# A change to a kernel

A Trainium2 kernel in raw Bass. Each change is traced through the code before it is run; then its result is given, and at the end why.

## The inputs

From the reference program:

~~~python
D_MODEL = 2048
BATCH = 1
SEQ = 256
DEPTH = 1
PLE_DIM = 256
N_HEADS = 16
HEAD_DIM = 128
D_ATTN = N_HEADS * HEAD_DIM
D_RNN = ((4 * D_MODEL // 3 + 255) // 256) * 256
N_RNN_BLOCKS = 16
RNN_BLOCK = D_RNN // N_RNN_BLOCKS
CONV_WIDTH = 4
LRU_C = 8.0
D_FF = ((8 * D_MODEL + 3 * 256 - 1) // (3 * 256)) * 256
Q_BLOCK = 128
EPS = 1e-6
IN_WIDTHS = (D_RNN, D_RNN, D_ATTN, D_ATTN, D_ATTN, D_MODEL, D_MODEL)
D_IN = sum(IN_WIDTHS)
IN_SPLIT_POINTS = tuple(int(v) for v in np.cumsum(IN_WIDTHS)[:-1])
DEPTH_2 = 2
D_MIX = D_MODEL
A_HEADS = 4
A_HEAD_DIM = 128
A_QK_HALF = A_HEAD_DIM // 2
D_A = A_HEADS * A_HEAD_DIM
B_HEADS = 8
B_HEAD_DIM = 128
D_B = B_HEADS * B_HEAD_DIM
DILATED_PATTERNS = ((128, 1), (512, 4), (2048, 16))
D_C = D_MIX - D_A - D_B
CONV_WIDTH_2 = 31
BLOCK = 128
N_BUCKETS = 32
MAX_DISTANCE = 2048
N_ATTN_HEADS = A_HEADS + B_HEADS
ALPHA = (2 * DEPTH_2) ** 0.25
BETA = (8 * DEPTH_2) ** -0.25
EPS_2 = 1e-5
D_IN_2 = sum(IN_SIZES)
def setup_inputs(seed=0):
    out = dict(first_inputs(seed))
    for name, value in second_inputs(seed + 1).items():
        if name != "x":
            out[name + "_2"] = value
    return out
def setup_inputs(seed=0):
    import zlib
    import numpy as np
    out = dict(_drawn_inputs(seed))
    spreads = {}
    factors = {'g_mix': 5.259,
     'b_rg_a': 8.0,
     'b_rg_x': 8.0,
     'q_gain': 8.0,
     'k_gain': 8.0,
     'g_ffn': 4.262,
     'g_ple': 27.907,
     'diff_lambda_2': 6.755,
     'diff_head_gain_2': 43.367,
     'conv_b_2': 8.0,
     'conv_ln_g_2': 41.856,
     'conv_ln_b_2': 38.124}
    for name, (base, spread) in spreads.items():
        noise = np.random.default_rng([zlib.crc32(name.encode()), seed]).standard_normal(out[name].shape)
        drawn = base * np.exp(spread * noise) if base else spread * noise
        out[name] = __import__('jax').numpy.asarray(drawn.astype(out[name].dtype))
    for name, factor in factors.items():
        out[name] = (out[name] * factor).astype(out[name].dtype)
    return out
~~~

## The kernel

This version passes the check below. Parts that the changes do not touch are left out, as marked.

~~~python
import numpy as np
from contextlib import ExitStack
from collections import namedtuple
import concourse.bass as bass
from concourse import mybir
STOP = None
P = 128
T = 256
NB = T // P
D = 2048
DC = D // P
RNN = 2816
RC = RNN // P
# ... lines 14 to 18 left out
TAPS2 = 31
COLS = 256
SLOTS = 4
UK = 4
NBUCK = 32
HEADS2 = 12
CONVC = 4
EPS = 1e-6
EPS2 = 1e-5
ALPHA = 4.0 ** 0.25
# ... lines 29 to 53 left out
    after = np.tril(np.ones((P, P), np.float32), -1)
    ones = np.ones((P, P), np.float32)
    flip = np.ascontiguousarray(eye[:, ::-1])
    before = np.triu(np.ones((P, P), np.float32), 1)
# ... lines 58 to 62 left out
    add = np.zeros((HEADS2, 384), np.float32)
# ... lines 64 to 67 left out
class Counts:
    def __init__(self, eng, who, turns, real):
        self.eng, self.who, self.turns, self.real = eng, who, turns, real
        self.n, self.per, self.var, self.first, self.loops = {}, {}, None, 0, 0
    def add(self, key, m=1):
        self.n[key] = self.n.get(key, 0) + m
    def value(self, key, extra=0, div=1, mul=1):
        n = self.n.get(key, 0) + extra
        if self.var is None:
            return mul * (n // div)
        k = self.per.get(key, 0)
        if k == 0:
            return mul * (n // div)
        assert k % div == 0 or not self.real
        k //= div
        c = mul * (n // div - self.first * k)
        v = self.var * (mul * k) if mul * k != 1 else self.var
        return v + c if c >= 0 else v - (-c)
    def next(self, key, m=1, mul=1):
        self.add(key, m)
        return self.value(key, mul=mul)
    def loop(self, first, last, body):
# ... lines 90 to 97 left out
        self.first = first
# ... lines 99 to 103 left out
        assert not self.real or met == {k: self.per.get(k, 0) for k in met}, (name, met, self.per)
        self.turns[name] = met
# ... lines 106 to 116 stand in the diff
def each_unit(K):
    return {0: [min(UK, K - k) // 2 for k in range(0, K, UK)]}
# ... lines 119 to 129 left out
def program(nc, A, turns, real):
# ... lines 131 to 136 left out
    with ctx:
        def sb(name, shape, dt=fp):
            return ctx.enter_context(nc.sbuf_tensor(name, shape, dt))
        RAW = sb("RAW", [P, SLOTS, UK, COLS])
        WH = sb("WH", [P, SLOTS, UK, COLS], fr)
        WL = sb("WL", [P, SLOTS, UK, COLS], fr)
        XRES = sb("XRES", [P, DC, T])
        XH = sb("XH", [P, DC, 2 * T], fr)
        with nc.sbuf_tensor("YH", [P, RC, 2 * T], fr) as YH:
            pass
        AL = sb("AL", [P, 2 * RC * T])
        MIX = sb("MIX", [P, DC, T])
        F = sb("F", [P, RC * T])
        RT = sb("RT", [P, 16 * T])
        G = sb("G", [P, 2, 2, T])
        TT = sb("TT", [P, 2, 2, T])
        MATS = sb("MATS", [P, 4 * P])
        VEC = sb("VEC", [P, VEC_TILES * P])
        DER = sb("DER", [P, 128])
        PG = ctx.enter_context(nc.psum_tensor("PG", [P, 4, 512], fp))
        PX = ctx.enter_context(nc.psum_tensor("PX", [P, 4, 512], fp))
        strip_dram = nc.dram_tensor("bias_strip", [HEADS2, 384], fp).ap()
        IDENT, AFTER, ONES, FLIP = (MATS[:, P * i:P * i + P] for i in range(4))
        Fv = F[:, :]
        XC = F[:, :].rearrange("p (c t) -> p c t", t=T)
        RTc = RT[:, :].rearrange("p (c t) -> p c t", t=T)
        Gf = G[:, :, :, :].rearrange("p a b t -> p a (b t)")
        Tf = TT[:, :, :, :].rearrange("p a b t -> p a (b t)")
        def vec(name, i=0, m=1):
            at = VEC_AT[name] + i
            return VEC[:, at:at + m] if isinstance(at, int) else VEC[:, bass.ds(at, m)]
        EPS_AP, EPS2_AP = EPS, EPS2
        VEC_DMAS = sum(1 + (at % P + rows - 1) // P for at, rows in
                       ((VEC_AT[n], r) for n, r in VEC_ROWS))
        TP_STRIP, TP_P, TP_OUT = DC // 2 + 3, DC // 2 + 2, DC // 2 + 3
# ... lines 172 to 177 stand in the diff
        QR = F[:, 0:1024].rearrange("p (a n) -> p a n", a=2)
        SQ2 = F[:, 1024:2048].rearrange("p (a n) -> p a n", a=2)
        V = F[:, 2048:2560].rearrange("p (a n) -> p a n", a=4)
        L = F[:, 2560:3328].rearrange("p (a n) -> p a n", a=2)
        SP = F[:, 3328:4096].rearrange("p (a n) -> p a n", a=2)
# ... lines 183 to 188 stand in the diff
        SG = F[:, 1024:1536]
        SQa = F[:, 1536:2048]
        HCW = 32 + T
        HC = MIX[:, 0:5, :].rearrange("p c t -> p (c t)")[:, 0:CONVC * HCW].rearrange("p (c t) -> p c t", t=HCW)
        CA = MIX[:, 6:10, :]
        SC = MIX[:, 10:14, :]
        SC_SQ = MIX[:, 0:CONVC, :]
        PN = MIX[:, 14:16, :].rearrange("p c t -> p (c t)")
        RR = F[:, 0:T]
        ACC = F[:, 512:1024]
# ... lines 199 to 204 stand in the diff
        MIXf = MIX[:, :, :].rearrange("p c t -> p (c t)")
# ... lines 206 to 216 left out
        def seq(w, K, col, X, width=2, base=0):
            return [Group(w, K, col + COLS * j, COLS * width, X, base) for j in range(width)]
        phases = []
# ... lines 220 to 235 left out
        at = 0
        for h, K in enumerate(FF_PARTS):
# ... lines 238 to 247 left out
        for l in range(2):
            w2, wp, wo = wv(A["w_in_2"][l]), wv(A["conv_pw_2"][l]), wv(A["w_out_2"][l])
# ... lines 250 to 253 left out
            phases.append(Phase(f"conf{l}", 1, [Group(w2, DC, c, 0, XH) for c in cb], each_unit(DC)))
            phases.append(Phase(f"dil{l}", 4, [Group(w2, DC, B0 + 1024 * o, COLS, XH) for o in range(4)]))
# ... lines 256 to 264 stand in the diff
            names = [p.name for p in phases]
            phases = phases[:names.index(STOP) + 1]
        NAMES = ["raw0", "raw1", "raw2", "raw3",
# ... lines 268 to 286 left out
                 "chain",
# ... lines 288 to 293 stand in the diff
                 "bd",
# ... lines 295 to 303 left out
        def pair(X, i):
            return X[:, 2 * i:2 * i + 2, :] if isinstance(i, int) else X[:, bass.ds(2 * i, 2), :]
        def hi2(X, i, base=0):
# ... lines 307 to 309 left out
        def lo2(X, i, base=0):
# ... lines 311 to 340 left out
        def _(pool):
# ... lines 342 to 357 left out
            for h in range(HEADS2):
# ... lines 359 to 364 stand in the diff
            _c[i % 8] += 32 * len(pieces)
            strip_due.append(_c[i % 8])
        @block.scalar
        def _(act):
            c = Counts(act, "act", turns, real)
            def done(ins):
                ins.then_inc(s.achain, 1)
                act.wait_ge(s.achain, c.next("achain"))
# ... lines 373 to 375 left out
                    act.wait_ge(raw_sems[u % SLOTS], c.value("unit", SLOTS, div=SLOTS, mul=16))
# ... lines 377 to 381 left out
            def evacuated():
                act.wait_ge(s.evac, c.next("evac"))
            def from_dve():
                act.wait_ge(s.dve, c.next("dve"))
# ... lines 386 to 489 left out
            def post_rnn_out(i, j):
                evacuated()
                from_dve()
                nc.scalar.activation(hi2(XH, 2 * i + j), pair(MIX, 2 * i + j), ACT.Copy).then_inc(s.act, 1)
                act.wait_ge(s.act, c.next("act"))
            def post_fold(n):
                evacuated()
                from_dve()
                nc.scalar.activation(two(SQP), pair(XRES, n), ACT.Square).then_inc(s.act, 1)
                act.wait_ge(s.act, c.next("act"))
                split_pair(YH, n)
# ... lines 501 to 508 stand in the diff
                inverse_rms(Gf[:, 0, 0:T], Gf[:, 0, T:2 * T], PX[:, 0, 0:T], D, EPS)
                for q in range(DC // 2):
                    from_dve()
                    nc.scalar.activation(hi2(XH, q), TT[:, q % 2, :, :], ACT.Copy).then_inc(s.act, 1)
                    act.wait_ge(s.act, c.next("act"))
            def fold():
                act.wait_ge(s.ss, c.next("ss"))
                inverse_rms(MSQ, RR, PX[:, 0, 0:T], D, EPS)
            def tables():
                act.wait_ge(s.op, OPS_MIX)
                act.dma_start(MIXf[0:NBUCK, 3072:3072 + HEADS2], A["rel_bias_2"]).then_inc(s.tab, 16)
                act.dma_start(MIXf[0:NBUCK, 3100:3484], A["c_onehot"]).then_inc(s.tab, 16)
# ... lines 521 to 523 left out
            def p_high():
                act.wait_ge(s.tp, TP_P)
                nc.scalar.activation(hi2(YH, 0, base=DC), two(PX[:, 1, :]), ACT.Copy).then_inc(s.act, 1)
                act.wait_ge(s.act, c.next("act"))
            def post_gu(i, j, h):
                evacuated()
                first = h == 0 and isinstance(i, int) and i == 0
# ... lines 531 to 557 left out
            def soft(n):
                for x in range(n):
                    from_dve()
                    for b, (lo, up) in enumerate(((0, P), (P, 3 * P))):
                        last = nc.scalar.activation(S4[:, x, lo:up], S4[:, x, lo:up], ACT.Exp,
                                                    bias=der(D_RED + 2 * x + b),
# ... lines 564 to 566 left out
            def silu_gate():
                evacuated()
                nc.scalar.activation(Tf[:, 0, :], g(), ACT.Tanh, scale=0.5).then_inc(s.act, 1)
                act.wait_ge(s.act, c.next("act"))
            def diff_squares():
                from_dve()
                nc.scalar.activation(SQa, OA, ACT.Square).then_inc(s.sq, 1)
# ... lines 574 to 581 stand in the diff
                act.wait_ge(s.act, c.next("act"))
            def dil_out(i):
                from_dve()
                nc.scalar.activation(hi2(YH, i, base=4), two(OA), ACT.Copy).then_inc(s.act, 1)
                act.wait_ge(s.act, c.next("act"))
            def post_diffa(i, j):
                if j == 0:
# ... lines 589 to 591 left out
                    nc.scalar.activation(SC_SQ, CA, ACT.Square).then_inc(s.sq, 1)
                    act.wait_ge(s.sq, c.next("sq"))
                elif j == 1:
                    evacuated()
                    act.wait_ge(s.sumsq, c.next("sumsq"))
                    inverse_rms(PN[:, 0:T], PN[:, T:2 * T], PX[:, 1, 0:T], 512, EPS2)
                elif j == 2:
                    evacuated()
                    soft(4)
                else:
                    silu_gate()
                    from_dve()
                    nc.scalar.activation(SC_SQ, CA, ACT.Tanh, scale=0.5).then_inc(s.act, 1)
# ... lines 605 to 628 left out
            def tail():
                diff_squares()
                diff_out(1)
            def post_dil(i, j):
# ... lines 633 to 637 left out
                elif j == 2:
# ... lines 639 to 651 stand in the diff
                        ch = 2 * q + e
                        last = nc.scalar.activation(XRES[:, ch, :], TT[:, q % 2, e, :], ACT.Identity,
                                                    bias=vec("ln_b_2", 16 * l + ch))
                    if l == 0:
                        done(last)
                        nc.scalar.activation(hi2(XH, q), pair(XRES, q), ACT.Copy).then_inc(s.act, 1)
                        act.wait_ge(s.act, c.next("act"))
                    else:
                        last.then_inc(s.final, 1)
                        act.wait_ge(s.final, c.next("final"))
# ... lines 662 to 697 left out
            def post(name):
                return {
# ... lines 700 to 706 left out
                    "gu0": lambda i, j: post_gu(i, j, 0), "gu1": lambda i, j: post_gu(i, j, 1),
# ... lines 708 to 718 stand in the diff
                    continue
                fn, J = post(ph.name), len(ph.body)
                for j, grp in enumerate(ph.body):
# ... lines 722 to 728 stand in the diff
                        fn(i - 1, J - 1) if j == 0 else fn(i, j - 1)
                c.loop(1, ph.n, turn)
                pending = [lambda fn=fn, n=ph.n, J=J: fn(n - 1, J - 1)]
# ... lines 732 to 734 left out
        def _(dve):
            c = Counts(dve, "dve", turns, real)
            V_ = nc.vector
            def done(ins):
                ins.then_inc(s.chain, 1)
                dve.wait_ge(s.chain, c.next("chain"))
            def split(grp):
                for k, nk in grp.units():
                    u = c.n.get("unit", 0)
                    dve.wait_ge(s.hi, c.value("unit", 1))
                    V_.tensor_tensor(WL[:, u % SLOTS, 0:nk, :], RAW[:, u % SLOTS, 0:nk, :],
                                     WH[:, u % SLOTS, 0:nk, :].bitcast(fp), ALU.subtract).then_inc(s.lo, 1)
                    c.add("unit")
            def from_act(m=1):
# ... lines 749 to 755 stand in the diff
                c.add("group")
                dve.wait_ge(s.evac, c.value("group"))
                return Gf[:, par, :]
            def two(ap):
                return ap.rearrange("p (c t) -> p c t", t=T)
            def low(X, i, src, base=0):
# ... lines 762 to 769 stand in the diff
            def a_q(grp, i):
# ... lines 771 to 775 left out
            def a_v(grp, i):
                evacuate(grp)
                from_act()
                V_.scalar_tensor_tensor(QR[:, 1, :], QR[:, 1, :], vec("k_gain"), SQ2[:, 1, :], ALU.mult, ALU.mult)\
                    .then_inc(s.ready, 1)
# ... lines 781 to 898 left out
            def accumulate(n, src):
                if isinstance(n, int) and n == 0:
                    done(V_.tensor_copy(two(ACC), src))
                elif isinstance(n, int) and n == DC // 2 - 1:
                    V_.tensor_tensor(two(ACC), two(ACC), src, ALU.add).then_inc(s.ready, 1)
                    dve.wait_ge(s.ready, c.next("ready"))
                else:
                    done(V_.tensor_tensor(two(ACC), two(ACC), src, ALU.add))
# ... lines 907 to 910 left out
            def post_fold(grp, n, scale, gain):
                x = evacuate(grp)
                m = pair(XRES, n)
                V_.scalar_tensor_tensor(m, two(x), scale, m, ALU.mult, ALU.add).then_inc(s.dve, 1)
# ... lines 915 to 918 left out
                from_act()
# ... lines 920 to 933 stand in the diff
                                                      vec(gain, 2 * q + e), Gf[:, 0, T:2 * T], ALU.mult, ALU.mult)
                    ins.then_inc(s.dve, 1)
                    dve.wait_ge(s.dve, c.next("dve"))
                    if q:
                        low(XH, q - 1, TT[:, (q - 1) % 2, :, :])
                low(XH, DC // 2 - 1, TT[:, (DC // 2 - 1) % 2, :, :])
# ... lines 940 to 971 left out
            def post_ple(grp, i, j):
# ... lines 973 to 980 left out
                V_.scalar_tensor_tensor(m, TT[:, 1, :, :], 0.5, m, ALU.mult, ALU.add).then_inc(s.dve, 1)
                dve.wait_ge(s.dve, c.next("dve"))
                low(XH, n, m)
            def post_conf(grp, i, j, l):
# ... lines 985 to 989 left out
                elif j in (1, 3):
                    evacuate(grp)
# ... lines 992 to 1005 stand in the diff
                    for ch in range(CONVC):
                        row = (l * TAPS2) * CONVC + ch
                        at = tap * CONVC + row
                        off = tap + 2
                        src = HC[:, ch, off:off + T] if isinstance(tap, int) else \
                            HC[:, ch, bass.ds(off, T)]
                        if isinstance(tap, int) and tap == 0:
                            ins = V_.tensor_scalar(CA[:, ch, :], src, vec("conv_dw_2", at),
                                                   vec("conv_b_2", CONVC * l + ch), ALU.mult, ALU.add)
# ... lines 1015 to 1025 stand in the diff
                    ab = AB[:, h, :] if isinstance(h, int) else AB[:, bass.ds(h, 1), :].squeeze(1)
                    V_.scalar_tensor_tensor(S4[:, x, 0:P], PX[:, x, 0:P], scale, ab[:, P:2 * P], ALU.mult, ALU.add)
# ... lines 1028 to 1040 left out
            def gate(grp, tell=False):
# ... lines 1042 to 1044 left out
                if tell:
                    ins.then_inc(s.dve, 1)
                    dve.wait_ge(s.dve, c.next("dve"))
                transposed()
            def gated():
                dve.wait_ge(s.heads2, c.next("heads2"))
                V_.scalar_tensor_tensor(OA, PX[:, 3, :], 0.5, SG, ALU.mult, ALU.mult).then_inc(s.dve, 1)
                dve.wait_ge(s.dve, c.next("dve"))
            def diff_gated():
                dve.wait_ge(s.heads2, c.next("heads2"))
                V_.tensor_copy(OA, PX[:, 3, :]).then_inc(s.dve, 1)
# ... lines 1056 to 1062 stand in the diff
                low(YH, m, two(OA))
            def diff_softmax(m, l):
# ... lines 1065 to 1077 left out
            def post_dil(grp, i, j, l):
# ... lines 1079 to 1085 left out
                elif j == 2:
# ... lines 1087 to 1090 left out
                    for h in range(2):
                        for b, (lo, up) in enumerate(((0, P), (P, 3 * P))):
                            x = S4[:, h, lo:up]
                            ins = V_.tensor_scalar(x, x, der(D_RED + 16 + 2 * h + b), None, ALU.mult)
                    ins.then_inc(s.ready, 1)
# ... lines 1096 to 1103 stand in the diff
                    gated()
                    low(YH, 3, two(OA), base=4)
                    dve.wait_ge(s.sum, c.next("sum"))
                    done(V_.tensor_scalar(PN[:, T:2 * T], PX[:, 0, 0:T], -1.0 / 512, None, ALU.mult))
                    V_.tensor_tensor(CA, CA, PN[:, T:2 * T].unsqueeze(1).broadcast_to([P, CONVC, T]), ALU.add)\
                        .then_inc(s.dve, 1)
# ... lines 1110 to 1119 stand in the diff
                    done(ins)
                    for ch in range(CONVC):
                        ins = V_.tensor_scalar(CA[:, ch, :], CA[:, ch, :], vec("conv_ln_b_2", CONVC * l + ch), None,
# ... lines 1123 to 1154 left out
                else:
                    gate(grp)
# ... lines 1157 to 1179 stand in the diff
                        else:
# ... lines 1181 to 1188 stand in the diff
                    if l == 0:
                        low(XH, q, pair(XRES, q))
            for q in range(DC // 2):
                dve.wait_ge(s.tp, q + 1)
                V_.tensor_copy(pair(XRES, q), two(PG[:, q % 4, :])).then_inc(s.tpd, 1)
# ... lines 1194 to 1214 left out
            def post(name):
                return {
# ... lines 1217 to 1231 left out
                    "diffa0": lambda g_, i, j: post_diffa(g_, i, j, 0),
# ... lines 1233 to 1244 stand in the diff
                    continue
                fn, J, B = post(ph.name), len(ph.body), ph.body
                for j, grp in enumerate(B):
# ... lines 1248 to 1254 stand in the diff
                        fn(B[J - 1], i - 1, J - 1) if j == 0 else fn(B[j - 1], i, j - 1)
                c.loop(1, ph.n, turn)
                pending = [lambda fn=fn, B=B, n=ph.n, J=J: fn(B[J - 1], n - 1, J - 1)]
# ... lines 1258 to 1265 left out
        def _(pe):
# ... lines 1267 to 1275 stand in the diff
                    pe.wait_ge(s.lo, c.value("unit", 1))
                    if n < len(fresh) and fresh[n]:
                        pe.wait_ge(s.op, c.next("op", fresh[n]))
                    for kk in range(nk):
                        x = grp.X[:, grp.base + k0 + kk, :]
# ... lines 1281 to 1294 stand in the diff
                pe.wait_ge(s.sq, c.next("sq", m))
            def sum_features(bank, src, first, last):
                return mm(PX[:, bank, 0:src.shape[-1]], ONES, src, start=first, stop=last)
# ... lines 1298 to 1317 left out
            def heads_out(tell):
                ready()
                for h in range(2):
                    o = T * h
                    mm(PX[:, 3, o:o + T], V[:, 2 * h, :], W[:, h, 0:T], start=True, stop=False)
                    last = mm(PX[:, 3, o + P:o + T], V[:, 2 * h + 1, :], W[:, h, T:T + P], start=False, stop=True)
                last.then_inc(tell, 1)
# ... lines 1325 to 1355 left out
            def add_pair(src, q, bank, first, last):
                squares_in()
# ... lines 1358 to 1367 stand in the diff
                if j == 0:
# ... lines 1369 to 1440 left out
            def after_diffb(i, j):
# ... lines 1442 to 1445 left out
                elif j == 4:
                    evac_of_k()
                    pe.wait_ge(s.op, c.value("op", 2))
# ... lines 1449 to 1464 stand in the diff
                if q >= 4:
                    pe.wait_ge(s.tpd, q - 3)
                for e in range(2):
                    for b in range(NB):
                        at = T * e + P * b
                        src = D * b + P * (2 * q + e)
# ... lines 1471 to 1478 left out
            for q in range(DC // 2):
                ins = add_pair(MIX, q, 0, q == 0, q == DC // 2 - 1)
            ins.then_inc(s.ss, 1)
            pe.wait_ge(s.tpd, DC // 2 + 1)
            for ph in phases:
# ... lines 1484 to 1487 left out
                def turn(i):
# ... lines 1489 to 1495 stand in the diff
                c.loop(1, ph.n, turn)
# ... lines 1497 to 1511 left out
def kernel(**inputs):
# ... lines 1513 to 1517 left out
    for real in (False, True):
        nc = _bacc.Bacc("TRN2", target_bir_lowering=False, num_devices=1)
        arrays, A = {}, {}
        for name, a in data.items():
            arrays[f"in_{name}_dram"] = a
            A[name] = nc.dram_tensor(f"in_{name}_dram", a.shape, mybir.dt.from_np(a.dtype), kind="ExternalInput").ap()
        A["out"] = nc.dram_tensor("out_0_dram", (1, T, D), mybir.dt.float32, kind="ExternalOutput").ap()
# ... lines 1525 to 1527 left out
~~~

## The check

Each version is built for the chip and then run in the instruction-level simulator with its race detector on. The run must end, and the outputs must be finite and agree with the reference within bounds. A version can fail by a data race, a semaphore race, a deadlock, NaN or inf, wrong values, a read of memory that it has not written, or a refusal by the build. The simulator fills memory that was never written with NaN and refuses most reads of bytes that still belong to an earlier tile. The race detector takes semaphore waits and drains, with what follows from them, as order. Queue order serves between TensorE's matmuls and transposes, except in the row-tile case below; on another engine it does not order a compute instruction's write after an earlier compute instruction's read, whatever the distance. It also counts as data races, when nothing orders them, two engines on one PSUM bank and 32-partition quadrant, reads included; two matmuls from different row tiles of one tiling mode into one bank and quadrant; and two Pool instructions in which different Q7 cores both read or both write the same 16 partitions, the cores being counted from each operand's start partition. A wait on an engine's compute instruction covers its earlier compute instructions. Most reads of SBUF or PSUM bytes last written under another tensor's name are refused, padding included.

## Change 1, to the kernel above

~~~diff
--- before.py
+++ after.py
@@ -106,11 +106,12 @@
         for k, v in met.items():
             self.n[k] = start.get(k, 0) + v * (last - first)
 class Group:
-    def __init__(self, W, K, col, step, X, base=0, turn=0):
-        self.W, self.K, self.col, self.step, self.X, self.base, self.turn = W, K, col, step, X, base, turn
+    def __init__(self, W, K, col, step, X, base=0, part=None, opens=True, closes=True, ahead=0, seen=None):
+        self.W, self.K, self.col, self.step, self.X, self.base = W, K, col, step, X, base
+        self.part, self.opens, self.closes, self.ahead = part or slice(None), opens, closes, ahead
+        self.seen = seen or len(self.units())
     def units(self):
-        first = [(k, min(UK, self.K - k)) for k in range(0, self.K, UK)]
-        return first[self.turn:] + first[:self.turn]
+        return [(k, min(UK, self.K - k)) for k in range(0, self.K, UK)][self.part]
 class Phase:
     def __init__(self, name, n, body, fresh=None):
         self.name, self.n, self.body, self.fresh = name, n, body, fresh or {}
@@ -172,6 +173,8 @@
         TPD_STRIP = TPD_OUT = DC // 2 + 2
         OPS_MIX = DC // 2 + DC // 2 + RC // 2 + DC // 2
         GATES_FROM = 8 * 3 + 8 + 8
+        POOL_TAPS = 15
+        CB = RT[:, 12 * T:16 * T].rearrange("p (c t) -> p c t", t=T)
         D_HBA, D_HBX, D_SP, D_NSP, D_QG, D_HG, D_NLAM, D_RED = 0, 22, 44, 66, 88, 89, 91, 93
         def der(at, m=1):
             return DER[:, at:at + m]
@@ -183,6 +186,7 @@
         T1 = F[:, 4096:4864].rearrange("p (a n) -> p a n", a=2)
         W = F[:, 4864:5632].rearrange("p (a n) -> p a n", a=2)
         KEEP = RT[:, 1024:1408]
+        PT = (MIX[:, 5, :], F[:, 4608:4608 + T])
         S4 = F[:, 2560:4096].rearrange("p (a n) -> p a n", a=4)
         PTS = W
         OA = F[:, 4096:4608]
@@ -199,6 +203,9 @@
         SQP = F[:, 1024:1536]
         MSQ = F[:, 1536:1536 + T]
         NW = F[:, 1792:1792 + T]
+        ACC2 = F[:, 2048:2560]
+        PILOT = F[:, 2560:2560 + T]
+        SQ6 = F[:, 2816:2816 + 6 * T].rearrange("p (c t) -> p c t", t=T)
         BDS = AL[:, 0:8 * 1024].rearrange("p (s m n) -> p s m n", s=8, m=2)
         TA, TX, AA, TE = (AL[:, 8192 + 768 * q:8192 + 768 * q + 768].rearrange("p (c t) -> p c t", t=T)
                           for q in range(4))
@@ -256,9 +263,12 @@
             phases.append(Phase(f"diffa{l}", 1, diff[0]))
             q, k, v, g = diff[1]
             phases.append(Phase(f"diffb{l}", 1, [q, pw[0], k, pw[1], v, g], {1: [6]}))
-            phases.append(Phase(f"tail{l}", 0, []))
-            out = [Group(wo, DC, 0, 0, YH, turn=1), Group(wo, DC, COLS, 0, YH)]
-            phases.append(Phase(f"outa{l}", 1, out, {0: [0, 0, 3, 1]}))
+            U = DC // UK
+            out = [Group(wo, DC, 0, 0, YH, part=slice(1, U), closes=False),
+                   Group(wo, DC, COLS, 0, YH, part=slice(1, U), closes=False, ahead=1),
+                   Group(wo, DC, 0, 0, YH, part=slice(0, 1), opens=False, seen=2 * U - 1),
+                   Group(wo, DC, COLS, 0, YH, part=slice(0, 1), opens=False)]
+            phases.append(Phase(f"outa{l}", 1, out, {0: [0, 0, 3], 2: [1]}))
             phases.append(Phase(f"outb{l}", 3, seq(wo, DC, 2 * COLS, YH)))
             phases.append(Phase(f"ln{l}", 0, []))
         if STOP:
@@ -288,6 +298,8 @@
                  "achain",
                  "ready",
                  "strip0", "strip1", "strip2", "strip3", "strip4", "strip5", "strip6", "strip7",
+                 "glu",
+                 "taps",
                  "conv",
                  "wiped",
                  "xc",
@@ -359,6 +371,26 @@
                 rows = strip_dram[h, :]
                 toeplitz = bass.AP(tensor=rows.tensor, offset=rows.offset, ap=[[1, P], [1, T]])
                 pool.dma_start(MIXf[:, T * h:T * h + T], toeplitz).then_inc(s.tb, 16)
+            n = 0
+            for l in range(2 if not STOP else 0):
+                pool.wait_ge(s.glu, l + 1)
+                for tap in range(TAPS2 - POOL_TAPS, TAPS2):
+                    for h in range(2):
+                        opening = tap == TAPS2 - POOL_TAPS
+                        for ch in (2 * h, 2 * h + 1):
+                            to = CB[:, ch, :] if opening else PT[ch % 2]
+                            ins = nc.gpsimd.tensor_scalar(to, HC[:, ch, tap + 2:tap + 2 + T],
+                                                          vec("conv_dw_2", (l * TAPS2 + tap) * CONVC + ch), None,
+                                                          ALU.mult)
+                        n += 1
+                        ins.then_inc(s.taps, 1)
+                        pool.wait_ge(s.taps, n)
+                        if not opening:
+                            for ch in (2 * h, 2 * h + 1):
+                                ins = nc.gpsimd.tensor_tensor(CB[:, ch, :], CB[:, ch, :], PT[ch % 2], ALU.add)
+                            n += 1
+                            ins.then_inc(s.taps, 1)
+                            pool.wait_ge(s.taps, n)
         strip_due = []
         _c = [0] * 8
         for i, (j0, pieces) in enumerate(strips):
@@ -501,8 +533,9 @@
             def two(ap):
                 return ap.rearrange("p (c t) -> p c t", t=T)
             def inverse_rms(ms, r, ss, width, eps):
+                done(nc.scalar.activation(r, ss, ACT.Ln, scale=1.0 / width, bias=eps))
                 nc.scalar.activation(ms, ss, ACT.Identity, scale=1.0 / width, bias=eps)
-                nc.scalar.activation(r, ss, ACT.Sqrt, scale=1.0 / width, bias=eps).then_inc(s.act, 1)
+                nc.scalar.activation(r, r, ACT.Exp, scale=-0.5).then_inc(s.act, 1)
                 act.wait_ge(s.act, c.next("act"))
             def norm():
                 act.wait_ge(s.ss, c.next("ss"))
@@ -574,8 +607,8 @@
                 act.wait_ge(s.sq, c.next("sq"))
             def diff_out(m):
                 act.wait_ge(s.rms, c.next("rms"))
-                nc.scalar.activation(Tf[:, 1, :], PX[:, 3, :], ACT.Sqrt, scale=1.0 / P, bias=EPS2_AP)\
-                    .then_inc(s.act, 1)
+                done(nc.scalar.activation(Tf[:, 1, :], PX[:, 3, :], ACT.Ln, scale=1.0 / P, bias=EPS2_AP))
+                nc.scalar.activation(Tf[:, 1, :], Tf[:, 1, :], ACT.Exp, scale=-0.5).then_inc(s.act, 1)
                 act.wait_ge(s.act, c.next("act"))
                 from_dve()
                 nc.scalar.activation(hi2(YH, m), two(OA), ACT.Copy).then_inc(s.act, 1)
@@ -639,13 +672,23 @@
                     soft(2)
                 elif j == 3:
                     silu_gate()
+            def post_outa(i, j):
+                if j == 0:
+                    tail()
+                elif j >= 2:
+                    evacuated()
+            def post_out(n):
+                evacuated()
+                from_dve()
+                if isinstance(n, int) and n == 2:
+                    nc.scalar.activation(SQ6, XRES[:, 0:6, :], ACT.Square).then_inc(s.act, 1)
+                    act.wait_ge(s.act, c.next("act"))
+                else:
+                    nc.scalar.activation(two(SQP), pair(XRES, n), ACT.Square).then_inc(s.act, 1)
+                    act.wait_ge(s.act, c.next("act"))
             def ln(l):
-                for q in range(8):
-                    from_dve()
-                    nc.scalar.activation(pair(XC, q), pair(XRES, q), ACT.Square).then_inc(s.sq, 1)
-                    act.wait_ge(s.sq, c.next("sq"))
-                act.wait_ge(s.sumsq, c.next("sumsq"))
-                inverse_rms(Gf[:, 0, 0:T], Gf[:, 0, T:2 * T], PX[:, 1, 0:T], D, EPS2)
+                from_dve()
+                inverse_rms(MSQ, Gf[:, 0, T:2 * T], Gf[:, 0, 0:T], 1, EPS2)
                 for q in range(8):
                     from_dve()
                     for e in range(2):
@@ -708,11 +751,10 @@
                     "gu2": lambda i, j: post_gu(i, j, 2),
                     "down0": post_plain, "down1": post_plain, "down2": lambda i, j: post_fold(4 * i + j), "proj": post_plain,
                     "ple": post_ple, "conf": post_conf, "dil": post_dil, "diffa": post_diffa, "diffb": post_diffb,
-                    "outa": post_plain, "outb": post_plain,
+                    "outa": post_outa, "outb": lambda i, j: post_out(2 * i + (j + 2)),
                 }.get(name) or post(name[:-1])
-            between = {"tables": tables, "tail0": tail, "tail1": tail,
-                       "ln0": lambda: ln(0), "ln1": lambda: ln(1)}
-            pending = [norm, derive]
+            between = {"tables": tables, "ln0": lambda: ln(0), "ln1": lambda: ln(1)}
+            pending, later = [norm], [derive]
             for ph in phases:
                 if ph.name in between:
                     pending.append(between[ph.name])
@@ -722,7 +764,8 @@
                     split(grp)
                     for job in pending:
                         job()
-                    pending = [lambda fn=fn, j=j: fn(0, j)]
+                    pending = [lambda fn=fn, j=j: fn(0, j)] + later
+                    later = []
                 def turn(i):
                     for j, grp in enumerate(ph.body):
                         split(grp)
@@ -749,7 +792,7 @@
                 dve.wait_ge(s.act, c.next("act", m))
             def evacuate(grp, dst=None):
                 par = c.n.get("group", 0) % 2
-                dve.wait_ge(s.unit, c.next("seen", len(grp.units())))
+                dve.wait_ge(s.unit, c.next("seen", grp.seen))
                 out = G[:, par, :, :] if dst is None else dst
                 V_.reduce_sum(out, PG[:, 2 * par:2 * par + 2, :].rearrange("p b (h t) -> p b t h", h=2), AX)\
                     .then_inc(s.evac, 1)
@@ -762,8 +805,10 @@
                 from_act()
                 V_.tensor_tensor(lo2(X, i, base), src, hi2(X, i, base).bitcast(fp), ALU.subtract).then_inc(s.op, 1)
                 dve.wait_ge(s.op, c.next("op"))
-            def newton(ms, r, tmp):
-                done(V_.reciprocal(r, r))
+            def inverse_root(ms, r, tmp, told=None):
+                from_act()
+                if told:
+                    told()
                 done(V_.scalar_tensor_tensor(tmp, ms, -0.5, r, ALU.mult, ALU.mult))
                 done(V_.tensor_tensor(tmp, tmp, r, ALU.mult))
                 done(V_.scalar_tensor_tensor(r, tmp, 1.5, r, ALU.add, ALU.mult))
@@ -920,14 +965,12 @@
                 accumulate(n, two(SQP))
                 low(YH, n, TT[:, 0, :, :])
             def fold():
-                from_act()
-                newton(MSQ, RR, NW)
+                inverse_root(MSQ, RR, NW)
             def over_rms(x):
                 V_.tensor_tensor(two(x), two(x), RR.unsqueeze(1).broadcast_to([P, 2, T]), ALU.mult).then_inc(s.dve, 1)
                 dve.wait_ge(s.dve, c.next("dve"))
             def norm(gain):
-                from_act()
-                newton(Gf[:, 0, 0:T], Gf[:, 0, T:2 * T], Gf[:, 1, 0:T])
+                inverse_root(Gf[:, 0, 0:T], Gf[:, 0, T:2 * T], Gf[:, 1, 0:T])
                 for q in range(DC // 2):
                     for e in range(2):
                         ins = V_.scalar_tensor_tensor(TT[:, q % 2, e, :], XRES[:, 2 * q + e, :],
@@ -992,14 +1035,13 @@
                     from_act()
                     done(V_.tensor_scalar(Tf[:, 1, :], Tf[:, 0, :], 0.5, 0.5, ALU.mult, ALU.add))
                     x = HC[:, h:h + 2, 32:32 + T]
-                    done(V_.tensor_tensor(x, x, TT[:, 1, :, :], ALU.mult))
+                    V_.tensor_tensor(x, x, TT[:, 1, :, :], ALU.mult).then_inc(s.glu if j == 3 else s.chain, 1)
+                    dve.wait_ge(s.glu if j == 3 else s.chain, c.next("glu" if j == 3 else "chain"))
                 else:
                     x = evacuate(grp)
                     from_act()
                     V_.scalar_tensor_tensor(SC[:, 2 * (j - 4):2 * (j - 4) + 2, :], TT[:, 0, :, :], 1.0, two(x),
                                             ALU.add, ALU.mult)
-                if j == 5:
-                    taps(0, 3, l)
             def taps(k, m, l):
                 for t in range(m):
                     tap = k + t
@@ -1015,11 +1057,11 @@
                         else:
                             ins = V_.scalar_tensor_tensor(CA[:, ch, :], src, vec("conv_dw_2", at), CA[:, ch, :],
                                                           ALU.mult, ALU.add)
-                    if isinstance(tap, int) and tap == TAPS2 - 1:
-                        ins.then_inc(s.conv, 1)
+                    done(ins)
+                    if isinstance(tap, int) and tap == TAPS2 - POOL_TAPS - 1:
+                        dve.wait_ge(s.taps, (4 * POOL_TAPS - 2) * (l + 1))
+                        V_.tensor_tensor(CA, CA, CB, ALU.add).then_inc(s.conv, 1)
                         dve.wait_ge(s.conv, c.next("conv"))
-                    else:
-                        done(ins)
             def scores(n, scale, head):
                 for x in range(n):
                     h = head(x)
@@ -1056,7 +1098,6 @@
                 dve.wait_ge(s.dve, c.next("dve"))
             def diff_out(m, l):
                 from_act()
-                done(V_.reciprocal(Tf[:, 1, :], Tf[:, 1, :]))
                 done(V_.scalar_tensor_tensor(OA, OA, der(D_HG + l), Tf[:, 1, :], ALU.mult, ALU.mult))
                 V_.scalar_tensor_tensor(OA, OA, 0.5, SG, ALU.mult, ALU.mult).then_inc(s.dve, 1)
                 dve.wait_ge(s.dve, c.next("dve"))
@@ -1096,8 +1137,11 @@
                     dve.wait_ge(s.ready, c.next("ready"))
                 else:
                     gate(grp)
-                at, m = ((0, 2), (2, 2), (4, 2), (6, 1))[j]
-                taps(7 * i + (3 + at), m, l)
+                at, m = ((0, 1), (1, 2), (3, 0), (3, 1))[j]
+                taps(4 * i + at, m, l)
+            def sums_read():
+                V_.tensor_copy(NW[:, 0:1], PN[:, 0:1]).then_inc(s.ready, 1)
+                dve.wait_ge(s.ready, c.next("ready"))
             def post_diffa(grp, i, j, l):
                 if j == 0:
                     evacuate(grp, two(QR[:, 0, :]))
@@ -1110,10 +1154,7 @@
                     dve.wait_ge(s.dve, c.next("dve"))
                 elif j == 1:
                     evacuate(grp, two(QR[:, 1, :]))
-                    from_act()
-                    V_.tensor_copy(NW[:, 0:1], PN[:, 0:1]).then_inc(s.ready, 1)
-                    dve.wait_ge(s.ready, c.next("ready"))
-                    newton(PN[:, 0:T], PN[:, T:2 * T], NW)
+                    inverse_root(PN[:, 0:T], PN[:, T:2 * T], NW, sums_read)
                     for ch in range(CONVC):
                         ins = V_.scalar_tensor_tensor(CA[:, ch, :], CA[:, ch, :], vec("conv_ln_g_2", CONVC * l + ch),
                                                       PN[:, T:2 * T], ALU.mult, ALU.mult)
@@ -1157,23 +1198,59 @@
             def tail(l):
                 diff_gated()
                 diff_out(1, l)
-            def post_out(grp, i, j, at=0):
+            def post_outa(grp, j, l):
+                if j == 0:
+                    tail(l)
+                elif j >= 2:
+                    x = evacuate(grp)
+                    m = pair(XRES, j - 2)
+                    done(V_.scalar_tensor_tensor(m, m, ALPHA, two(x), ALU.mult, ALU.add))
+                    if j == 2:
+                        V_.tensor_copy(two(ACC), m).then_inc(s.ready, 1)
+                        dve.wait_ge(s.ready, c.next("ready"))
+            def post_out(grp, n):
                 x = evacuate(grp)
-                n = 2 * i + (j + at)
                 m = pair(XRES, n)
                 done(V_.scalar_tensor_tensor(m, m, ALPHA, two(x), ALU.mult, ALU.add))
-                accumulate(n, m)
+                if isinstance(n, int) and n == 2:
+                    dve.wait_ge(s.sum, c.next("sum"))
+                    done(V_.tensor_scalar(PILOT, PX[:, 0, 0:T], -1.0 / (2 * P), None, ALU.mult))
+                    V_.tensor_tensor(XRES[:, 0:6, :], XRES[:, 0:6, :],
+                                     PILOT.unsqueeze(1).broadcast_to([P, 6, T]), ALU.add).then_inc(s.dve, 1)
+                    dve.wait_ge(s.dve, c.next("dve"))
+                    done(V_.tensor_tensor(two(ACC), pair(XRES, 0), pair(XRES, 1), ALU.add))
+                    done(V_.tensor_tensor(two(ACC), two(ACC), m, ALU.add))
+                    from_act()
+                    done(V_.tensor_tensor(two(ACC2), pair(SQ6, 0), pair(SQ6, 1), ALU.add))
+                    done(V_.tensor_tensor(two(ACC2), two(ACC2), pair(SQ6, 2), ALU.add))
+                else:
+                    V_.tensor_tensor(m, m, PILOT.unsqueeze(1).broadcast_to([P, 2, T]), ALU.add).then_inc(s.dve, 1)
+                    dve.wait_ge(s.dve, c.next("dve"))
+                    done(V_.tensor_tensor(two(ACC), two(ACC), m, ALU.add))
+                    from_act()
+                    ins = V_.tensor_tensor(two(ACC2), two(ACC2), two(SQP), ALU.add)
+                    if isinstance(n, int) and n == DC // 2 - 1:
+                        ins.then_inc(s.ready, 1)
+                        dve.wait_ge(s.ready, c.next("ready"))
+                    else:
+                        done(ins)
             def ln(l):
+                v, r, mean, tmp = Gf[:, 0, 0:T], Gf[:, 0, T:2 * T], Gf[:, 1, 0:T], Gf[:, 1, T:2 * T]
                 dve.wait_ge(s.sum, c.next("sum"))
-                mean = Gf[:, 0, T:2 * T]
                 done(V_.tensor_scalar(mean, PX[:, 0, 0:T], -1.0 / D, None, ALU.mult))
+                done(V_.tensor_tensor(tmp, mean, mean, ALU.mult))
+                V_.scalar_tensor_tensor(v, PX[:, 0, T:2 * T], 1.0 / D, tmp, ALU.mult, ALU.subtract).then_inc(s.dve, 1)
+                dve.wait_ge(s.dve, c.next("dve"))
+                def centre(q):
+                    m = pair(XRES, q)
+                    done(V_.tensor_tensor(m, m, mean.unsqueeze(1).broadcast_to([P, 2, T]), ALU.add))
+                EARLY = 5
+                for q in range(EARLY):
+                    centre(q)
+                inverse_root(MSQ, r, tmp)
                 for q in range(DC // 2):
-                    V_.tensor_tensor(pair(XRES, q), pair(XRES, q), mean.unsqueeze(1).broadcast_to([P, 2, T]), ALU.add)\
-                        .then_inc(s.dve, 1)
-                    dve.wait_ge(s.dve, c.next("dve"))
-                from_act()
-                newton(Gf[:, 0, 0:T], Gf[:, 0, T:2 * T], Gf[:, 1, 0:T])
-                for q in range(DC // 2):
+                    if q >= EARLY:
+                        centre(q)
                     if q >= 2:
                         if l == 0:
                             low(XH, q - 2, pair(XRES, q - 2))
@@ -1181,8 +1258,7 @@
                             dve.wait_ge(s.final, q - 1)
                     for e in range(2):
                         ins = V_.scalar_tensor_tensor(TT[:, q % 2, e, :], XRES[:, 2 * q + e, :],
-                                                      vec("ln_g_2", DC * l + 2 * q + e), Gf[:, 0, T:2 * T],
-                                                      ALU.mult, ALU.mult)
+                                                      vec("ln_g_2", DC * l + 2 * q + e), r, ALU.mult, ALU.mult)
                     ins.then_inc(s.dve, 1)
                     dve.wait_ge(s.dve, c.next("dve"))
                 for q in (6, 7):
@@ -1233,12 +1309,12 @@
                     "diffa1": lambda g_, i, j: post_diffa(g_, i, j, 1),
                     "diffb0": lambda g_, i, j: post_diffb(g_, i, j, 0),
                     "diffb1": lambda g_, i, j: post_diffb(g_, i, j, 1),
-                    "outa0": post_out, "outa1": post_out,
-                    "outb0": lambda g_, i, j: post_out(g_, i, j, 2), "outb1": lambda g_, i, j: post_out(g_, i, j, 2),
+                    "outa0": lambda g_, i, j: post_outa(g_, j, 0), "outa1": lambda g_, i, j: post_outa(g_, j, 1),
+                    "outb0": lambda g_, i, j: post_out(g_, 2 * i + (j + 2)),
+                    "outb1": lambda g_, i, j: post_out(g_, 2 * i + (j + 2)),
                 }[name]
-            between = {"tables": lambda: None, "tail0": lambda: tail(0), "tail1": lambda: tail(1),
-                       "ln0": lambda: ln(0), "ln1": lambda: ln(1)}
-            pending = [lambda: norm("g_mix"), derive]
+            between = {"tables": lambda: None, "ln0": lambda: ln(0), "ln1": lambda: ln(1)}
+            pending, later = [lambda: norm("g_mix")], [derive]
             for ph in phases:
                 if ph.name in between:
                     pending.append(between[ph.name])
@@ -1248,7 +1324,8 @@
                     split(grp)
                     for job in pending:
                         job()
-                    pending = [lambda fn=fn, grp=grp, j=j: fn(grp, 0, j)]
+                    pending = [lambda fn=fn, grp=grp, j=j: fn(grp, 0, j)] + later
+                    later = []
                 def turn(i):
                     for j, grp in enumerate(B):
                         split(grp)
@@ -1267,9 +1344,9 @@
             c = Counts(pe, "pe", turns, real)
             mm = nc.tensor.matmul
             def group(grp, fresh=(), mid=None):
-                par = c.n.get("group", 0) % 2
-                if c.n.get("group", 0) >= 2:
-                    pe.wait_ge(s.evac, c.value("group", -1))
+                par = (c.n.get("group", 0) + grp.ahead) % 2
+                if grp.opens and c.n.get("group", 0) >= 2:
+                    pe.wait_ge(s.evac, c.value("group", grp.ahead - 1))
                 units = grp.units()
                 for n, (k0, nk) in enumerate(units):
                     slot = c.n.get("unit", 0) % SLOTS
@@ -1281,14 +1358,16 @@
                         for j in range(2):
                             b = 2 * par + j
                             cs = slice(P * j, P * j + P)
-                            mm(PG[:, b, :], WH[:, slot, kk, cs], x, start=n == 0 and kk == 0, stop=False)
+                            mm(PG[:, b, :], WH[:, slot, kk, cs], x, start=grp.opens and n == 0 and kk == 0,
+                               stop=False)
                             last = mm(PG[:, b, T:2 * T], WL[:, slot, kk, cs], x[:, 0:T], start=False,
-                                      stop=n == len(units) - 1 and kk == nk - 1)
+                                      stop=grp.closes and n == len(units) - 1 and kk == nk - 1)
                     last.then_inc(s.unit, 1)
                     c.add("unit")
                     if mid and n in mid:
                         mid[n]()
-                c.add("group")
+                if grp.closes:
+                    c.add("group")
             def ready():
                 pe.wait_ge(s.ready, c.next("ready"))
             def squares_in(m=1):
@@ -1358,10 +1437,12 @@
                 for e in range(2):
                     ins = sum_features(bank, src[:, 2 * q + e, :], first and e == 0, last and e == 1)
                 return ins
-            def sum_acc(tell):
+            def sum_acc(tell, squares=False):
                 ready()
-                sum_features(0, ACC[:, 0:T], True, False)
-                sum_features(0, ACC[:, T:2 * T], False, True).then_inc(tell, 1)
+                for n, src in enumerate((ACC, ACC2) if squares else (ACC,)):
+                    for e in range(2):
+                        last = mm(PX[:, 0, T * n:T * n + T], ONES, src[:, T * e:T * e + T], start=e == 0, stop=e == 1)
+                last.then_inc(tell, 1)
             def after_gu0(i, j):
                 if not (isinstance(i, int) and i == 0):
                     return
@@ -1449,16 +1530,19 @@
                     z_soft(2)
                 elif j == 5:
                     pt_soft(2)
-            tail_mid = {1: lambda: heads_out(s.heads2), 2: diff_sum}
+            def after_outa(i, j):
+                if j == 0:
+                    heads_out(s.heads2)
+            def after_outb(i, j):
+                if isinstance(i, int) and i == 0 and j == 0:
+                    sum_acc(s.sum)
             def ln():
-                sum_acc(s.sum)
-                for q in range(8):
-                    last = add_pair(XC, q, 1, q == 0, q == 7)
-                last.then_inc(s.sumsq, 1)
+                sum_acc(s.sum, squares=True)
             after = {"attn": after_attn, "gate_a0": after_gate_a0, "gate_r": after_gate_r, "gu0": after_gu0,
                      "gu1": after_gu1, "ple": after_ple, "dil0": after_dil, "dil1": after_dil,
-                     "diffa0": after_diffa, "diffa1": after_diffa, "diffb0": after_diffb, "diffb1": after_diffb}
-            between = {"tables": lambda: None, "tail0": lambda: None, "tail1": lambda: None, "ln0": ln, "ln1": ln}
+                     "diffa0": after_diffa, "diffa1": after_diffa, "diffb0": after_diffb, "diffb1": after_diffb,
+                     "outa0": after_outa, "outa1": after_outa, "outb0": after_outb, "outb1": after_outb}
+            between = {"tables": lambda: None, "ln0": ln, "ln1": ln}
             pe.wait_ge(s.mats, 16)
             pe.wait_ge(s.x_in, 16)
             for q in range(DC // 2):
@@ -1489,7 +1573,7 @@
                     for j, grp in enumerate(ph.body):
                         first = isinstance(i, int) and i == 0
                         group(grp, ph.fresh.get(j, ()) if first else (),
-                              tail_mid if first and j == 0 and ph.name[:4] == "outa" else None)
+                              {1: diff_sum} if j == 1 and ph.name[:4] == "outa" else None)
                         if hook:
                             hook(i, j)
                 turn(0)
~~~

### Trace

**1. The diff, hunk by hunk.**
- `Group`: `turn` becomes `part, opens, closes, ahead, seen`.
- `POOL_TAPS = 15`, `CB = RT[3072:4096]`, `PT = (MIX[:,5], F[4608:4864])`.
- `ACC2 = F[2048:2560]`, `PILOT = F[2560:2816]`, `SQ6 = F[2816:4352]`.
- `outa` becomes four groups; the `tail` phases go. Semaphores `glu` and `taps` are new.
- Pool computes 15 convolution taps per layer.
- ACT: Sqrt becomes Ln then Exp; `post_outa`, `post_out` and `ln` change; `derive` runs later.
- DVE: `inverse_root` replaces `newton`; taps are redistributed; `post_outa`, `post_out` and `ln` are rewritten with a pilot mean.
- PE: `group` handles split groups; `sum_acc` can also sum squares; `heads_out` and `diff_sum` move; the `ln` squares go.

**2. Unit counts in `outa`.** U = 16/4 = 4. Groups 0 and 1 have units k = 4, 8, 12; groups 2 and 3 have k = 0. PE raises `s.unit` 3, 3, 1, 1 times. DVE evacuates only for j = 2 and 3, with `seen` 7, then 1. The totals are 7 and 8, matching. The eight units per phase are as before.

**3. Banks in `outa`.** Let N be the group count. Group 0: par N%2, waits evac >= N-1. Group 1: `ahead=1`, par (N+1)%2, waits evac >= N. Group 2: par N%2, no wait, then the count is N+1. Group 3: par (N+1)%2. DVE evacuates at N%2, then (N+1)%2. Does a start in between clear group 0's bits? Group 1 writes the other pair of PG banks, and `heads_out` and `diff_sum` write PX[3]. Group 2 has `opens=False`, so its first matmul accumulates. The partial sum survives.

**4. Is there a wait cycle around the tail?** DVE order: split g0, `post_diffb` j=5, split g1, `tail`, split g2, evacuate in j=2 after split g3. PE order: g0, `heads_out`, g1 units 0 and 1, `diff_sum`, g1 unit 2, g2, g3. Group 1's third unit reuses the slot of g0's second unit, which PE frees without the tail. `heads_out` waits on `ready`, which precedes the tail. ACT splits g1 and then runs `diff_squares`, so `diff_sum` gets its `sq`. The op waits were 0,0,3,1 in one group; they are now 0,0,3 in g0 and 1 in g2, with chunks 0–3 read only from g2 on. The old order also required the 3 before the tail's op. Group 1's wait on evac N is met by `post_diffb` j=5. No cycle appears.

**5. Tap arithmetic.** DVE calls `taps(4 * i + at, m, l)` with (0,1),(1,2),(3,0),(3,1). Trip 0 covers 0, 1–2, 3; trip 1 covers 4–7; trip 3 covers 12–15. Tap 0 has an int index and sets the bias. Tap 15 = 31-15-1 comes from the closing call with i = 3, also an int. Pool covers 16–30. All 31 are done once, and the weight index `(l * TAPS2 + tap) * CONVC + ch` equals DVE's `at`.

**6. The `taps` count.** The opening tap raises it twice, the other 14 raise it four times: 2 + 56 = 58 = 4*15-2. DVE waits 58, then 116. Pool keeps n across layers. `glu` is raised once per layer at j = 3 and Pool waits for l+1. Only Pool raises `taps` and only DVE raises `glu`, so no other increment can meet these waits.

**7. Pool's buffers.** The Trainium skill's GPSIMD page warns that consecutive Pool instructions are no barrier between the cores. Every dependent pair here has a `pool.wait_ge(s.taps, n)` between, and the two channels of a pair write different PT halves. All operands start at partition 0 and lie in SBUF. HC occupies 1152 of MIX[0:5]'s 1280 columns, so MIX[5] is outside it; PT[1] lies between OA (ends 4608) and W (starts 4864). T1 covers 4096:4864; do its users meet Pool? T1's users are `a_soft` and `a_w` of the first block's attention, which ends before the first `glu`, and layer 1's Pool work starts at its `glu`, later than layer 0's tail. Maximum window: 30+2+256 = 288 = HCW. SC_SQ over HC is written after the convolution ends.

CB at RT[3072:4096] starts right after 12 blocks of T; where AB lives is in a left-out line. DVE reads CB only after `s.taps`, and Pool rewrites it after the next `glu`, which follows DVE's waited `conv`.

**8. Ln and Exp.** `done(... ACT.Ln ...)` separates the write of r from Exp's in-place read. The Identity writing `ms` precedes the Exp that raises `s.act`, and a wait on an engine's compute instruction covers its earlier compute ones. In `diff_out` no refinement follows, but the skill's measured exp error of 165 ULP is about 2e-5 relative. `inverse_root` keeps one `from_act`; `sums_read` still follows it.

**9. The pilot.** j = 2 of `outa` copies pair 0 to ACC and raises `ready`; PE's `after_outb(0,0)` sums 256 features and raises `s.sum`. DVE at n = 2 multiplies by -1/256 and shifts chunks 0–5. ACT waits `s.dve`, squares six chunks and raises `s.act`; DVE adds three pairs into ACC2. n = 3 to 6 shift and accumulate; n = 7 comes as an int and raises `ready`. In `outb` each n costs one `dve` and one `act` on both sides. ACC is overwritten after `s.sum`, so after PE's read. V and S4 beneath ACC2, PILOT and SQ6 had their PE readers before `s.sum`; OA, also beneath SQ6, is used by ACT and DVE only, and ACT writes SQ6 after DVE's later `s.dve`. SQP is rewritten after the next `s.dve`, behind DVE's waited read.

**10. `ln`.** `sum_acc` fills PX[0] columns 0:256 completely, then starts columns 256:512. The second start clears the bank's bits, not data, and the first sum needs no further add. mean = -S/D, v = Q/D - mean²; the shift cancels in the variance. ACT adds EPS2 into MSQ; DVE's `tmp` is rewritten after `from_act`. One `dve` replaces the eight, and ACT has one `from_dve` instead of eight; the 8 `sq` and the `sumsq` go on both sides. Pairs 0–4 are centred early, 5–7 in the loop, each once. Result XRES is then scaled by r and `ln_g_2`.

**11. `conf` j = 5 without its taps.** SC's write has no increment of its own. The following evacuation increments later on DVE and is waited, and it covers the earlier write. TT[0] is rewritten by ACT only after a later evacuation.

**12. `derive` later.** ACT and DVE both place it after the first post, so their paired counts move alike. Its body, its scratch and `a_q` are left out; nothing printed shows `a_q` reading DER.

**13. Weighing.** No count, bank or order printed gives a fault. The remaining uncertainty is the hidden `derive` scratch and AB's place. The riskiest new access is Pool's read of HC and writes to CB and PT beside DVE and ACT; `pool.wait_ge(s.glu, l + 1)` and DVE's `dve.wait_ge(s.taps, (4 * POOL_TAPS - 2) * (l + 1))` close it. The forecast is that the version passes.

Verdict before the run: it passes the check (chance of passing: 77 in 100).

### Result

The version passed the check.

## Why change 1 passed

A near version failed with a data race:

~~~text
PsumBankConflict: PSUM bank conflict (core 0): Activation READ(PX) and the earlier DVE READ(PX) both use PSUM bank 4, partitions 0-31, and nothing orders them: the earlier instruction is DVE instruction #15 and engine Activation is only synchronized with DVE instructions through #10.
Prior Instruction I-7419 : DVE TensorScalarPtr wait:S[s_ss]>=1 out=[dt.float32@G_set:[[1024, 128], [1, 256]]] in=[dt.float32@PX_set:[[2048, 128], [1, 256]], 0.00048828125, 0.000001] op0=AluOpType.mult reverse0=False op1=AluOpType.add reverse1=False apply_transpose=False is_tensor_scalar_addr=False is_scalar_tensor_tensor=False is_tensor_tensor_scan=False negate_second_output=False  update:S[s_chain]++1
[cut]
~~~

From that version to this one (the hunks that bear on the fault; 5 others are left out):

~~~diff
--- before.py
+++ after.py
@@ -533,11 +533,12 @@
             def two(ap):
                 return ap.rearrange("p (c t) -> p c t", t=T)
-            def inverse_rms(r, ss, width, eps):
+            def inverse_rms(ms, r, ss, width, eps):
                 done(nc.scalar.activation(r, ss, ACT.Ln, scale=1.0 / width, bias=eps))
+                nc.scalar.activation(ms, ss, ACT.Identity, scale=1.0 / width, bias=eps)
                 nc.scalar.activation(r, r, ACT.Exp, scale=-0.5).then_inc(s.act, 1)
                 act.wait_ge(s.act, c.next("act"))
             def norm():
                 act.wait_ge(s.ss, c.next("ss"))
-                inverse_rms(Gf[:, 0, T:2 * T], PX[:, 0, 0:T], D, EPS)
+                inverse_rms(Gf[:, 0, 0:T], Gf[:, 0, T:2 * T], PX[:, 0, 0:T], D, EPS)
                 for q in range(DC // 2):
                     from_dve()
@@ -805,6 +806,5 @@
                 V_.tensor_tensor(lo2(X, i, base), src, hi2(X, i, base).bitcast(fp), ALU.subtract).then_inc(s.op, 1)
                 dve.wait_ge(s.op, c.next("op"))
-            def inverse_root(ms, r, tmp, ss, width, eps, told=None):
-                done(V_.tensor_scalar(ms, ss, 1.0 / width, eps, ALU.mult, ALU.add))
+            def inverse_root(ms, r, tmp, told=None):
                 from_act()
                 if told:
@@ -966,12 +966,10 @@
                 low(YH, n, TT[:, 0, :, :])
             def fold():
-                dve.wait_ge(s.ss, c.next("ss"))
-                inverse_root(MSQ, RR, NW, PX[:, 0, 0:T], D, EPS)
+                inverse_root(MSQ, RR, NW)
             def over_rms(x):
                 V_.tensor_tensor(two(x), two(x), RR.unsqueeze(1).broadcast_to([P, 2, T]), ALU.mult).then_inc(s.dve, 1)
                 dve.wait_ge(s.dve, c.next("dve"))
             def norm(gain):
-                dve.wait_ge(s.ss, c.next("ss"))
-                inverse_root(Gf[:, 0, 0:T], Gf[:, 0, T:2 * T], Gf[:, 1, 0:T], PX[:, 0, 0:T], D, EPS)
+                inverse_root(Gf[:, 0, 0:T], Gf[:, 0, T:2 * T], Gf[:, 1, 0:T])
                 for q in range(DC // 2):
                     for e in range(2):
~~~

The place that could most easily break is the shared statistic in PX. In this version ACT alone reads it: `inverse_rms` runs Ln on `ss`, then `nc.scalar.activation(ms, ss, ACT.Identity, scale=1.0 / width, bias=eps)`, and its Exp raises `s.act`. DVE's `inverse_root(ms, r, tmp, told=None)` starts with `from_act()` and reads only SBUF.

The near version took the mean square on DVE instead: `done(V_.tensor_scalar(ms, ss, 1.0 / width, eps, ALU.mult, ALU.add))` after its own wait on `s.ss`. ACT's `norm` waits on the same `s.ss` and reads `PX[:, 0, 0:T]`, so two engines read one bank with nothing between them. The message names this: I-7419, scale 0.00048828125 (1/2048), 0.000001, `wait:S[s_ss]>=1`, output in G, so DVE's `norm`, against an Activation read of PX in bank 4, partitions 0-31. PG's four banks come first, so PX[0] is likely bank 4. The ACT instruction is not printed; likely it is the Ln. The `fold` call had the same form; the near version's `post_diffa` call is not printed, and the cut message shows neither.

The rule is the PSUM page's, and the message applies it: two engines on one bank and quadrant conflict, reads included.

The trace in hindsight. The forecast was right. Step 8 came nearest: it followed Ln, Identity and Exp, and "`inverse_root` keeps one `from_act`", but never asked which engines read `ss` in PX, so the risk the near version hit was not closed in words. Step 13 named Pool's accesses as riskiest instead. Recounts hold: `seen` 7 and 1, taps 16 and 15, `taps` 58 and 116, window 288. Steps 4, 7, 11 and 12 leaned in part on left-out lines (`ready` in `post_diffb`, AB, the start of `post_dil`, `derive`). The pass settles for the checker the doubts about `derive` and AB; it says nothing about the chip.

To carry over. When a change moves a statistic between ScalarE and VectorE, list every engine that reads its PSUM bank and the wait between them, since on trn2 two reads of one bank and quadrant also collide.
